# A change to a kernel

A Trainium2 kernel in Tile. Each change is traced through the code before it is run; then its result is given, and at the end why.

## The inputs

From the reference program:

~~~python
D_MODEL = 1024
BATCH = 1
SEQ = 256
DEPTH = 2
CHUNK = 64
N_A_LAYERS = DEPTH // 2
N_B_LAYERS = DEPTH - N_A_LAYERS
A_HEADS = 8
A_HEAD_K = 128
A_HEAD_V = 128
A_QK_WIDTH = A_HEADS * A_HEAD_K
A_V_WIDTH = A_HEADS * A_HEAD_V
A_CONV = 4
A_CONV_WIDTH = 2 * A_QK_WIDTH + A_V_WIDTH
A_IN_WIDTH = 2 * A_QK_WIDTH + 2 * A_V_WIDTH + 2 * A_HEADS
B_HEADS = 16
B_HEAD_DIM = 64
B_WIDTH = B_HEADS * B_HEAD_DIM
LEFT_CHUNKS = 8
BAND = (LEFT_CHUNKS + 1) * CHUNK
REL_CLIP = 256
FFN_DIM = 2816
FFN_CONV = 3
EPS = 1e-6
NEG_INF = -1e30
DEPTH_2 = 1
CTX_LEN = 256
GRID_W = 64
RET_HEADS = 4
RET_DK = 128
RET_DV = 128
RET_CHUNK = 128
RET_W = RET_HEADS * RET_DV
RET_SCALE = RET_DK ** -0.5
ATT_HEADS = 8
ATT_KV_HEADS = 2
ATT_GROUP = ATT_HEADS // ATT_KV_HEADS
ATT_HD = 64
ATT_W = ATT_HEADS * ATT_HD
ATT_SCALE = ATT_HD ** -0.5
Q_BLOCK = 128
MIX_W = RET_W + ATT_W
D_FF = 4 * D_MODEL
ROPE_BASE = 10000.0
RQ_OFF = 0
RK_OFF = RQ_OFF + RET_HEADS * RET_DK
RG_OFF = RV_OFF + RET_W
def setup_inputs(seed=0):
    out = dict(first_inputs(seed))
    for name, value in second_inputs(seed + 1).items():
        if name != "x":
            out[name + "_2"] = value
    return out
def setup_inputs(seed=0):
    import zlib
    import numpy as np
    out = dict(_drawn_inputs(seed))
    spreads = {}
    factors = {'a_out_norm': 4.377,
     'kv_norm': 8.0,
     'b_norm': 8.0,
     'b_rel_bias': 4.945,
     'f_norm': 2.922,
     'f_conv_b': 5.925,
     'final_norm': 2.784,
     'norm1_g_2': 8.0,
     'norm2_g_2': 8.0,
     'ret_gn_g_2': 8.0,
     'q_norm_g_2': 8.0,
     'k_norm_g_2': 8.0,
     'final_norm_g_2': 2.738}
    for name, (base, spread) in spreads.items():
        noise = np.random.default_rng([zlib.crc32(name.encode()), seed]).standard_normal(out[name].shape)
        drawn = base * np.exp(spread * noise) if base else spread * noise
        out[name] = jnp.asarray(drawn.astype(out[name].dtype))
    for name, factor in factors.items():
        out[name] = (out[name] * factor).astype(out[name].dtype)
    return out
~~~

## The kernel

This version passes the check below. Parts that the changes do not touch are left out, as marked.

~~~python
from contextlib import ExitStack, contextmanager
import numpy as np
import concourse.bass as bass
import concourse.tile as tile
from concourse import bacc, mybir
from concourse._compat import with_exitstack
from concourse.bass_utils import run_bass_kernel_spmd
F32 = mybir.dt.float32
F32R = mybir.dt.float32r
AF = mybir.ActivationFunctionType
ALU = mybir.AluOpType
AX = mybir.AxisListType
PSUM = bass.MemoryType.PSUM
S = 256
D = 1024
KD = 8
FF = 2816
KF = 22
FF2 = 4096
EPS = 1e-6
NVW = 1
XGN = (4, 3, 4)
# ... lines 23 to 29 stand in the diff
         "norm1", "norm2", "final2"]
COLS = {}
_off = 0
for _n, _w in [("gains", 72), ("a_conv", 96), ("a_on", 1), ("A_log", 8), ("ba_bias", 1), ("ba_sgn", 1),
               ("f_conv0", 132), ("f_conv1", 132), ("f_b0", 44), ("f_b1", 44), ("b_mod", 48),
               ("gn", 4), ("qg", 64), ("kg", 64), ("rate", 8)]:
    COLS[_n] = (_off, _w)
    _off += _w
NPAR = _off
NPAR0 = COLS["f_conv0"][0]
CMAT = ["tri", "suf", "maskM", "maskA", "lo16"]
def const_mats():
    r = np.arange(128)
    i, j = r[:, None], r[None, :]
    m = {}
    m["tri"] = (i <= j).astype(np.float32)
    m["suf"] = (i > j).astype(np.float32)
    m["maskM"] = (i > j).astype(np.float32)
    m["maskA"] = (j >= i).astype(np.float32)
    m["lo16"] = ((j // 16 % 2 == 0) & (i // 16 == j // 16 + 1)).astype(np.float32)
    return np.ascontiguousarray(np.concatenate([m[n] for n in CMAT], axis=1))
def rope_consts():
# ... lines 52 to 58 left out
    aa = np.concatenate([row[:, None] * af, col[:, None] * af], axis=-1)
# ... lines 60 to 63 left out
    tab = np.concatenate(out, axis=-1)
# ... lines 65 to 75 left out
def prep(x, a_norm, a_w_in, a_conv, a_A_log, a_dt_bias, a_out_norm, a_w_out, kv_norm, w_kv, b_norm,
# ... lines 77 to 96 left out
    d["par"] = np.ascontiguousarray(np.concatenate(parts, axis=1))
    d["cm"] = const_mats()
    d["ident"] = np.eye(128, dtype=np.float32)
# ... lines 100 to 104 left out
    d["w_a"] = units(np.concatenate([w[:, 1024:2048], w[:, 0:1024], w[:, 2048:4096]], axis=1), 256)
# ... lines 106 to 112 left out
    d["w_k"] = units(w_kv[:, :1024], 256)
    d["w_v"] = units(w_kv[:, 1024:], 256)
    d["w_q"] = units(b_w_q[0], 256)
    d["w_bo"] = units(b_w_out[0], 256)
    rb = np.full((128, 16, 384), -1e30, np.float32)
# ... lines 118 to 122 left out
    rb[:64, :, 0:64] = b0[:64, :, 0:64]
    rb[64:, :, 0:128] = b0[64:]
    rb[:64, :, 128:320] = b1[:64, :, 0:192]
    rb[64:, :, 128:384] = b1[64:]
    d["rb"] = rb
# ... lines 128 to 141 left out
def tile_kernel(ctx: ExitStack, tc: tile.TileContext, I: dict, out: bass.AP):
    nc = tc.nc
    V, A, T, G = nc.vector, nc.scalar, nc.tensor, nc.gpsimd
    tables = {AF.Silu: "silu_and_others", AF.Exp: "natural_log_exp_and_others",
              AF.Ln: "natural_log_exp_and_others"}
    state = {"set": None, "last": None}
# ... lines 148 to 150 left out
    def act(out, in_, func, **kw):
        def chain(i):
            if state["last"] is not None:
                tc.add_manual_dep(i.ins, state["last"].name, mybir.DependencyInfo(
                    mybir.DependencyClass.NoSync, mybir.DependencyReason.DATA), reason="table sets")
            state["last"] = i.ins
        name = tables.get(func)
        if name and name != state["set"]:
            chain(A.preload_act_table_set(name))
            state["set"] = name
        i = A.activation(out, in_, func, **kw)
        if name:
            chain(i)
        return i
    cst = ctx.enter_context(tc.tile_pool(name="cst", bufs=1))
    rawp = ctx.enter_context(tc.tile_pool(name="rawp", bufs=3))
    hip = ctx.enter_context(tc.tile_pool(name="hip", bufs=3))
    lop = ctx.enter_context(tc.tile_pool(name="lop", bufs=3))
    hp = ctx.enter_context(tc.tile_pool(name="hp", bufs=1))
    tp = ctx.enter_context(tc.tile_pool(name="tp", bufs=2))
    cur = {}
    pspool = ctx.enter_context(tc.tile_pool(name="ps", bufs=1, space=PSUM))
    used = {b: b for b in range(8)}
    def bank(role):
        b = min(cur["banks"][role], key=used.get)
        used[b] = max(used.values()) + 1
        return f"b{b}"
    def roles(**num):
        free = sorted(used, key=used.get)
        cur["banks"], cur["roles"] = {}, {}
        for role, (n, names) in num.items():
            cur["banks"][role], free = free[:n], free[n:]
            cur["roles"].update({name: role for name in names})
    def axp(shape, name="ax"):
        return pspool.tile(shape, F32, name=name, tag=bank(cur["roles"][name]))
    def mmp(name="mm"):
        return axp([128, 2, S], name)
# ... lines 188 to 191 left out
    def pc(name, i=0, n=1):
        o = COLS[name][0] + i
        return par0[:, o:o + n] if o < NPAR0 else par[:, o - NPAR0:o - NPAR0 + n]
# ... lines 195 to 201 left out
    modp = ctx.enter_context(tc.tile_pool(name="modp", bufs=1))
    mod = modp.tile([128, 48], F32, name="mod", tag="mod")
    modc = modp.tile([128, 16], F32, name="modc", tag="modc")
    ident = modp.tile([128, 128], F32, name="ident", tag="ident")
    def bc_mid(ap, n):
        return ap.unsqueeze(1).to_broadcast([ap.shape[0], n, ap.shape[1]])
    def wload(src, kt, c, parts=1, before=None, dve=False, site=None):
        pool = min(POOLS.get(site, 0), kt)
        raw = rawp.tile([128, kt, c], F32, name="raw", tag="raw")
        hi = hip.tile([128, kt, c], F32R, name="whi", tag="whi")
        lo = lop.tile([128, kt, c], F32R, name="wlo", tag="wlo")
        for i in range(parts):
            ks = slice(i * kt // parts, (i + 1) * kt // parts)
            if before:
                before(i)
            nc.sync.dma_start(out=raw[:, ks], in_=src.rearrange("p (k c) -> p k c", k=kt)[:, ks])
            (V.tensor_copy if dve else A.copy)(hi[:, ks], raw[:, ks])
            cut = (i + 1) * kt // parts - (pool // parts)
            for E, a, b in ((V, i * kt // parts, cut), (G, cut, (i + 1) * kt // parts)):
                if a < b:
                    E.tensor_tensor(out=lo[:, a:b], in0=raw[:, a:b], in1=hi[:, a:b], op=ALU.subtract)
        return hi, lo
    def mm3(ps, lh, ll, rh, rl, first, last):
        T.matmul(ps, lh, rh, start=first, stop=False)
        T.matmul(ps, lh, rl, start=False, stop=False)
        T.matmul(ps, ll, rh, start=False, stop=last)
    def proj_T(w, x, kt=KD, c=256):
        (wh, wl), (xh, xl) = w, x
        ps = mmp()
        for j in range(c // 128):
            for k in range(kt):
                cs = slice(j * 128, j * 128 + 128)
# ... lines 234 to 239 stand in the diff
        for k in range(KD):
            for j in range(2):
                cs = slice(j * 128, j * 128 + 128)
                mm3(pj[j], wh[:, k, cs], wl[:, k, cs], xh[:, k, :], xl[:, k, :], k == 0, k == KD - 1)
        return pj
    def proj_N(w, x):
        (wh, wl), (xh, xl) = w, x
        ps = mmp()
        for t in range(2):
            ts = slice(t * 128, t * 128 + 128)
            for k in range(KD):
                T.matmul(ps[:, t, :], xh[:, k, ts], wh[:, k, :], start=k == 0, stop=False)
                T.matmul(ps[:, t, :], xh[:, k, ts], wl[:, k, :], start=False, stop=False)
                T.matmul(ps[:, t, :], xl[:, k, ts], wh[:, k, :], start=False, stop=k == KD - 1)
        return ps
    def sumsq_add(acc, src, first, scale=None):
        n = src.shape[1]
        dst = acc if first else tp.tile([128, 2, S], F32, name="sq", tag="sq")[:, 0:n]
        if scale is None:
            act(dst, src, AF.Square)
        else:
            for j in range(n):
                act(dst[:, j, :], src[:, j, :], AF.Square, scale=scale[:, j:j + 1])
        if not first:
            V.tensor_tensor(out=acc, in0=acc, in1=dst, op=ALU.add)
    def rstd_of(ps, n, shape, tag="rstd", bufs=1, pool=None, late=False):
        y = tp.tile(shape, F32, name="ry", tag="ry" + tag, bufs=bufs)
        act(y, ps, AF.Ln, bias=epst, scale=1.0 / n)
        act(y, y, AF.Exp, scale=-0.5)
        t = (pool or tp).tile(shape, F32, name="rt", tag="rt" + tag, bufs=bufs)
        if late:
            V.tensor_scalar(out=t, in0=ps, scalar1=-0.5 / n, scalar2=-0.5 * EPS, op0=ALU.mult, op1=ALU.add)
            V.tensor_tensor(out=t, in0=t, in1=y, op=ALU.mult)
            V.tensor_tensor(out=t, in0=t, in1=y, op=ALU.mult)
            V.scalar_tensor_tensor(out=t, in0=t, scalar=1.5, in1=y, op0=ALU.add, op1=ALU.mult)
            return t
        act(t, y, AF.Square)
        V.scalar_tensor_tensor(out=t, in0=ps, scalar=n * EPS, in1=t, op0=ALU.add, op1=ALU.mult)
        V.tensor_scalar(out=t, in0=t, scalar1=-0.5 / n, scalar2=1.5, op0=ALU.mult, op1=ALU.add)
        V.tensor_tensor(out=t, in0=t, in1=y, op=ALU.mult)
        return t
    def fold(acc):
        V.tensor_tensor(out=acc[:, 0, :], in0=acc[:, 0, :], in1=acc[:, 1, :], op=ALU.add)
    def sumsq_last(acc, src, j, scale=None):
        sumsq_add(acc[:, 0:1, :], src, False, scale)
        if not j:
            fold(acc)
    def ones_sum(acc, name="ax"):
        ps = axp([128, S], name)
# ... lines 289 to 292 left out
    def sumsq(src):
        acc = tp.tile([128, 2, S], F32, name="acc", tag="acc", bufs=1)
# ... lines 295 to 298 left out
    xgp = ctx.enter_context(tc.tile_pool(name="xgp", bufs=1))
# ... lines 300 to 302 left out
    def split_gain(xg, src, gcol, ks):
        for k in ks:
            g = gcol[:, k:k + 1]
            act(xg[0][:, k, :], src[:, k, :], AF.Identity, scale=g)
            V.scalar_tensor_tensor(out=xg[1][:, k, :], in0=src[:, k, :], scalar=g,
                                   in1=xg[0][:, k, :], op0=ALU.mult, op1=ALU.subtract)
    def times_rstd(ps, rstd):
        u = tp.tile([128, 2, S], F32, name="un", tag="xn")
        if isinstance(ps, list):
            for j in range(2):
                V.tensor_tensor(out=u[:, j, :], in0=ps[j], in1=rstd, op=ALU.mult)
        else:
            V.tensor_tensor(out=u, in0=ps, in1=bc_mid(rstd, 2), op=ALU.mult)
        return u
    def split_mod(dst, src, rstd, gm, sh):
        xh, xl = dst
        for k in range(KD):
            xn = tp.tile([128, S], F32, name="xm", tag="xn")
            V.scalar_tensor_tensor(out=xn, in0=src[:, k, :], scalar=gm[:, k:k + 1], in1=rstd,
                                   op0=ALU.mult, op1=ALU.mult)
            act(xh[:, k, :], xn, AF.Identity, bias=sh[:, k:k + 1])
            V.scalar_tensor_tensor(out=xl[:, k, :], in0=xn, scalar=sh[:, k:k + 1], in1=xh[:, k, :],
                                   op0=ALU.add, op1=ALU.subtract)
        return xh, xl
    def split_norm(pool, src, rstd, gname, sfx=""):
        xh = pool.tile([128, KD, S], F32R, name="xh", tag="xh" + sfx, bufs=1)
        xl = pool.tile([128, KD, S], F32R, name="xl", tag="xl" + sfx, bufs=1)
        for p in range(4):
            xn = tp.tile([128, 2, S], F32, name="xn", tag="xn")
            for j in range(2):
                k = 2 * p + j
                V.scalar_tensor_tensor(out=xn[:, j, :], in0=src[:, k, :], scalar=gain(gname, k),
                                       in1=rstd, op0=ALU.mult, op1=ALU.mult)
            A.copy(xh[:, 2 * p:2 * p + 2, :], xn)
            (G if p < POOLS.get("X" + gname, 0) else V).tensor_tensor(out=xl[:, 2 * p:2 * p + 2, :], in0=xn, in1=xh[:, 2 * p:2 * p + 2, :],
                            op=ALU.subtract)
        return xh, xl
    def residual(h, u, ps, gate, js=(0, 1)):
# ... lines 341 to 349 left out
    def take(h, u, pj, gate, nxt, xg, acc, js=(0, 1)):
# ... lines 351 to 357 left out
    def out_start(wname, x):
        w = wload(I[wname][0], KD, 256, site=f"{wname}0")
        pj = [mmp(), mmp()]
        seen = []
        def feed(*ks):
            for k in ks:
                seen.append(k)
                for j in range(2):
                    cs = slice(j * 128, j * 128 + 128)
                    mm3(pj[j][:, j, :], w[0][:, k, cs], w[1][:, k, cs], x[0][:, k, :], x[1][:, k, :],
                        len(seen) == 1, len(seen) == KD)
            return pj
        return feed
    def out_residual(wname, x, h, gate=None, nxt=None, xg=None, first=None):
        xg = xg or xg_tiles()
        acc = tp.tile([128, 2, S], F32, name="acc", tag="acc", bufs=1)
        xh, xl = x
        if first:
            take(h, 0, first, gate, nxt, xg, acc)
        for u in range(1 if first else 0, 4):
            pj = [mmp()] * 2 if u < 3 else [mmp(), mmp()]
            wh, wl = wload(I[wname][u], KD, 256, site=f"{wname}{u}")
            for j in range(2):
                for k in range(KD):
                    cs = slice(j * 128, j * 128 + 128)
# ... lines 383 to 389 left out
    def delta(h):
# ... lines 391 to 394 left out
        with tc.tile_pool(name="dr", bufs=1, space=bass.MemoryType.DRAM) as dr, \
                tc.tile_pool(name="ph0", bufs=1) as ph, tc.tile_pool(name="ph0b", bufs=2) as pb:
            xg = xg_tiles()
# ... lines 398 to 413 left out
            rstd = rstd_fin(sumsq(h))
# ... lines 415 to 427 left out
            sm = [128, 2, 16]
# ... lines 429 to 492 left out
            kT = ph.tile([128, 8, S], F32, name="kT", tag="kT")
            qT = ph.tile([128, 8, S], F32, name="qT", tag="qT")
# ... lines 495 to 500 left out
            Pa = ph.tile(sys_, F32, name="P", tag="P")
            G.memset(Pa, 0.0)
            Xa = ph.tile([64, 16, 64], F32, name="X", tag="X")
# ... lines 504 to 507 left out
            Mt, at = {}, {}
# ... lines 509 to 511 left out
            def decays(hg, c):
                rp = axp(kv4, "rp")
                cs = slice(c * 128, c * 128 + 128)
                for hh in range(4):
                    T.matmul(rp[:, hh, :], gsel[:, hg * 4 + hh, cs], rows16[1][:, cs], start=True, stop=True)
                a = ph.tile(kv4, F32, name="at", tag=f"at{c}{hg}")
# ... lines 518 to 529 left out
            def query(u):
                ps = proj_T(wload(I["w_a"][4 + u], KD, 256, dve=True, site=f"a{4 + u}"), cur["x"])
                act(qT[:, 2 * u:2 * u + 2, :], conv4(ps, 2 * u), AF.Silu)
            def key(u):
                w = (w0, w1)[u] if u < 2 else wload(I["w_a"][u], KD, 256, site=f"a{u}")
                un = times_rstd(proj_T(w, xg), rstd)
                act(kT[:, 2 * u:2 * u + 2, :], conv4(un, 8 + 2 * u), AF.Silu)
# ... lines 537 to 581 left out
                tri_ = ph.tile([128, 16, 16], F32, name="T", tag="bar")
# ... lines 583 to 600 left out
            def inside(hg):
                for c in range(2):
                    kq = axp(kv4, "kq")
                    for hh in range(4):
                        cs = slice(c * 128, c * 128 + 128)
# ... lines 606 to 628 left out
            def upper16():
                pp = axp(blk, "pp")
# ... lines 631 to 647 left out
            def upper32():
                pp = axp(blk, "pp")
# ... lines 650 to 661 left out
            def upper64(c):
                pp = axp([64, 8, 64], "pp")
# ... lines 664 to 666 left out
            def value(u):
                ps = proj_T(vw.get(u) or wload(I["w_a"][8 + u], KD, 256, site=f"a{8 + u}"), cur["x"])
                y = conv4(ps, 16 + 2 * u)
                vs = y
                act(vs, y, AF.Silu)
                vp = axp([128, 2, 2, 128], "vp")
                for j in range(2):
                    for c in range(2):
                        T.transpose(vp[:, c, j, :], vs[:, j, c * 128:c * 128 + 128], ident)
                for j in range(2):
                    for c in range(2):
                        hd = 2 * u + j
                        act(bv[:, c, hd, :], vp[:, c, j, :], AF.Identity, scale=br[:, c, hd:hd + 1])
# ... lines 680 to 708 left out
            def normed(hg, c):
# ... lines 710 to 712 left out
                V.tensor_tensor(out=sq, in0=sq, in1=grp(qT, c, hg), op=ALU.add)
                ss = axp(kv4, "sp" if c else "op")
                T.matmul(ss, ones, sq, start=True, stop=True)
                r = tp.tile(kv4, F32, name="orr", tag="xn")
                act(r, ss, AF.Ln, bias=epsq, scale=1.0 / 128)
                act(r, r, AF.Exp, scale=-0.5)
                V.tensor_tensor(out=o, in0=o, in1=r, op=ALU.mult)
            yh = ph.tile([128, KD, S], F32R, name="yh", tag="P")
            yl = ph.tile([128, KD, S], F32R, name="yl", tag="bv")
            feeds = []
            def outputs(hg):
                for c in range(2):
                    r = at[c, hg]
                    V.scalar_tensor_tensor(out=r, in0=r, scalar=pc("a_on"), in1=grp(zs, c, hg),
                                           op0=ALU.mult, op1=ALU.mult)
                    A.copy(grp(yh, c, hg), r)
                    V.tensor_tensor(out=grp(yl, c, hg), in0=r, in1=grp(yh, c, hg), op=ALU.subtract)
                if not feeds:
                    feeds.append(out_start("w_ao", (yh, yl)))
                return feeds[0](*range(4 * hg, 4 * hg + 4))
            gp = {}
            steps.update(G=lambda u: gp.update({u: gate(u)}), S=lambda u: gated(u, gp[u]), N=normed,
                         O=lambda g: gp.update(first=outputs(g)))
            for step in LORDER.split():
                if step in steps:
                    steps[step]()
                else:
                    steps[step[0]](*[int(c) for c in step[1:]])
            return out_residual("w_ao", (yh, yl), h, nxt=gain("f_norm0", 0, 8), first=gp["first"])
    def conv_ffn(h, acc, xg, l, nxt, also, also_up, done=None):
        roles(mm=(7, ("mm",)), a=(1, ("ax",)))
        with tc.tile_pool(name=f"pf{l}", bufs=1) as ph, tc.tile_pool(name=f"pf{l}b", bufs=2) as pb:
            ps = proj_first(wload(I[f"w_up{l}"][0], KD, 256, site=f"up{l}0"), xg)
            rstd = rstd_fin(acc)
            x = split_norm(ph, h, rstd, f"f_norm{l}")
            hh_ = ph.tile([128, KF, S], F32R, name="hidh", tag="hidh")
            hl_ = ph.tile([128, KF, S], F32R, name="hidl", tag="hidl")
            for c in range(KF):
                if c:
                    ps = proj_T(wload(I[f"w_up{l}"][c], KD, 256, site=f"up{l}{c}"), xg if c < XGN[l] else x)
                if c < XGN[l]:
                    ps = times_rstd(ps, rstd)
                y = pb.tile([128, 2, S], F32, name="fy", tag="fy")
                for j in range(2):
                    ch = j * KF + c
                    act(y[:, j, :], ps[:, j, :], AF.Identity, scale=pc(f"f_conv{l}", 88 + ch),
                                 bias=pc(f"f_b{l}", ch))
                    for s in range(1, 3):
                        V.scalar_tensor_tensor(out=y[:, j, s:], in0=ps[:, j, :S - s],
                                               scalar=pc(f"f_conv{l}", (2 - s) * 44 + ch),
                                               in1=y[:, j, s:], op0=ALU.mult, op1=ALU.add)
                sg = pb.tile([128, S], F32, name="fsg", tag="fsg")
# ... lines 765 to 767 left out
                cur["at"] = A.copy(hh_[:, c, :], sg)
                E.tensor_tensor(out=hl_[:, c, :], in0=sg, in1=hh_[:, c, :], op=ALU.subtract)
                also_up(c)
            return down(f"w_dn{l}", 11, (hh_, hl_), h, nxt=nxt, also=also and (lambda i: also(ph, i)),
                        done=done)
    def down(wname, kt, x, h, gate=None, nxt=None, also=None, done=None):
        if not done:
            xg = xg_tiles() if nxt is not None else None
            acc = tp.tile([128, 2, S], F32, name="acc", tag="acc", bufs=1)
        xh, xl = x
        for u in range(4):
            pj = [mmp(), mmp()] if u in (0, 3) else [mmp()] * 2
            for i in range(4):
                j, b = (i // 2, i % 2) if u else (i % 2, i // 2)
                wh, wl = wload(I[wname][2 * (2 * u + j) + b], kt, 128, site=f"{wname}{4 * u + i}")
                if also:
                    also(4 * u + i)
                for k in range(kt):
                    kk = b * kt + k
                    mm3(pj[j][:, j, :], wh[:, k, :], wl[:, k, :], xh[:, kk, :], xl[:, kk, :],
                        kk == 0, kk == 2 * kt - 1)
                js = () if not b or u < 3 and not j else (j,) if u == 3 else (0, 1)
                if js and done:
                    residual(h, u, pj, gate, js)
                    done(2 * u + js[0], len(js))
                elif js:
                    take(h, u, pj, gate, nxt, xg, acc, js)
        return None if done else (h, acc, xg)
    def chunk_attention(h, acc, xg):
        roles(mm=(3, ("mm",)), s=(2, ("sp",)), p=(2, ("pp",)), o=(1, ("op", "ax")))
        with tc.tile_pool(name="pa", bufs=1) as ph, tc.tile_pool(name="pab", bufs=2) as pb:
            ps0 = proj_first(wload(I["w_k"][0], KD, 256, site="k0"), xg)
            rstd = rstd_fin(acc)
            rcol = ph.tile([128, 2], F32, name="rcol", tag="rcol")
            rps = axp([128, 2])
            for t in range(2):
                T.matmul(rps[:, t:t + 1], rstd[0:1, 128 * t:128 * t + 128], ones[0:1, 0:1],
                         start=True, stop=True)
            V.tensor_copy(rcol, rps)
            xq = split_norm(ph, h, rstd, "b_norm", "q")
            kT = ph.tile([128, 8, S], F32, name="kT1", tag="kT1")
            qT = ph.tile([128, 8, S], F32, name="qT1", tag="qT1")
# ... lines 810 to 884 stand in the diff
            raw = pool.tile([128, D], F32, name="mraw", tag="mraw", bufs=3)
            after(nc.sync.dma_start(out=raw, in_=I["w_mod"][j]), cur["at"])
            if j < 16:
                junk = tp.tile([128, D], mybir.dt.bfloat16, name="junk", tag="sq")
                V.scalar_tensor_tensor(out=junk, in0=raw, scalar=1.0, in1=cb["cc"], op0=ALU.mult,
                                       op1=ALU.mult, accum_out=modc[:, j:j + 1])
# ... lines 891 to 899 stand in the diff
    def mod_gain(pool, gname, m, i):
        gm = pool.tile([128, 8], F32, name="gm", tag="gm" + gname + str(i))
        V.scalar_tensor_tensor(out=gm, in0=m[:, 8 * i:8 * i + 8], scalar=1.0, in1=gain(gname, 0, 8),
                               op0=ALU.add, op1=ALU.mult)
        return gm
    cx = {}
# ... lines 906 to 911 stand in the diff
        fold(acc)
        cx["x"] = split_mod(xg_tiles(), cT, rstd_fin(acc), mod_gain(ph, "norm1", modc, 1), modc)
    def context(ph):
        cx["kT"] = ph.tile([128, 4, S], F32, name="ckT", tag="ckT")
        cx["v"] = ph.tile([128, 2, 512], F32, name="cv", tag="ckv")
        cx["kall"] = ph.tile([128, 512], F32, name="kall", tag="kall")
        cx["vall"] = ph.tile([128, 4, 128], F32, name="vall", tag="vall")
    def tok_transpose(dst, src, n, name="tt"):
        ps = axp([128, n, S], name)
        for j in range(n):
            for t in range(2):
                T.transpose(ps[:, j, t * 128:t * 128 + 128], src[:, t, j * 128:j * 128 + 128], ident)
        A.copy(dst, ps)
    def head_rstd(pool, ps, n, tag):
        sq = tp.tile([128, 2, n * 64], F32, name="hsq", tag="sq")
        act(sq, ps, AF.Square)
        ss = pool.tile([128, 2, n], F32, name="hss", tag="hss" + tag)
        V.tensor_reduce(out=ss, in_=sq.rearrange("p t (n d) -> p t n d", d=64), axis=AX.X, op=ALU.add)
        return rstd_of(ss, 64, [128, 2, n], "h" + tag)
    def rope(pool, ps, cos, sin, n, d, r=None):
# ... lines 932 to 938 left out
        o = pool.tile([128, 2, n * d], F32, name="rot", tag="rot", bufs=2)
        o4 = o.rearrange("p t (n d) -> p t n d", d=d)
        V.tensor_tensor(out=o4, in0=x, in1=cos.unsqueeze(2).to_broadcast(shp), op=ALU.mult)
        b = tp.tile(shp, F32, name="rb", tag="sq")
        hs = [128, 2, n, hf]
        V.tensor_tensor(out=b[:, :, :, 0:hf], in0=x[:, :, :, hf:d],
                        in1=sin[:, :, 0:hf].unsqueeze(2).to_broadcast(hs), op=ALU.mult)
        V.tensor_tensor(out=b[:, :, :, hf:d], in0=x[:, :, :, 0:hf],
                        in1=sin[:, :, hf:d].unsqueeze(2).to_broadcast(hs), op=ALU.mult)
        V.tensor_tensor(out=o4, in0=o4, in1=b, op=ALU.add)
        return o
    def second(h, accs, mx):
        with tc.tile_pool(name="pt", bufs=1) as ph, tc.tile_pool(name="ptb", bufs=2) as pb:
            roles(mm=(2, ("mm",)), t=(1, ("tt", "ax")), s=(2, ("sp", "rs")), p=(2, ("pp", "ro", "rt")),
# ... lines 953 to 964 left out
            gm = mod_gain(ph, "norm1", mod, 1)
            V.tensor_tensor(out=gm, in0=gm, in1=gain("final_norm", 0, 8), op=ALU.mult)
            x2 = [mx.tile([128, KD, S + 2], F32R, name=n, tag=n) for n in ("x2h", "x2l")]
            x = split_mod([t[:, :, 0:S] for t in x2], h, r2, gm, mod)
# ... lines 969 to 971 left out
            for u in range(2):
                ps = proj_N(wload(I["w_in2"][2 + u], KD, 256, site=f"c{2 + u}"), cx["x"])
                k = pb.tile([128, 2, 256], F32, name="ck", tag="rot")
                A.copy(k, ps)
                tok_transpose(cx["kT"][:, 2 * u:2 * u + 2, :], k, 2)
            for u in range(2):
                ps = proj_N(wload(I["w_in2"][4 + u], KD, 256, site=f"c{4 + u}"), cx["x"])
                A.copy(cx["v"][:, :, 256 * u:256 * u + 256], ps)
            ps = proj_N(wload(I["w_in2"][10], KD, 256, site="c10"), cx["x"])
            A.copy(cx["vall"][:, 0:2, :], ps[:, :, 128:256])
            r = head_rstd(ph, ps[:, :, 0:128], 2, "k")
            kc = pb.tile([128, 2, 2, 64], F32, name="kc", tag="rot")
            V.tensor_tensor(out=kc, in0=ps[:, :, 0:128].rearrange("p t (n d) -> p t n d", d=64),
                            in1=r.unsqueeze(3).to_broadcast([128, 2, 2, 64]), op=ALU.mult)
            kg4 = pc("kg", 0, 64).unsqueeze(1).to_broadcast([128, 4, 64])
# ... lines 987 to 991 left out
            for tab, gn in ((qtab, "qg"), (ktab, "kg")):
                for o in (0, 32):
                    V.tensor_tensor(out=tab[:, 0, :, o:o + 32], in0=acos[:, :, o:o + 32],
                                    in1=bc_mid(pc(gn, o, 32), 2), op=ALU.mult)
                    V.tensor_tensor(out=tab[:, 1, :, o:o + 32], in0=asin[:, :, o:o + 32],
                                    in1=bc_mid(pc(gn, 32 - o, 32), 2), op=ALU.mult)
# ... lines 998 to 1002 left out
            act(y, pc("rate", 0, 8), AF.Exp)
            V.tensor_scalar(out=u1, in0=y, scalar1=-1.0, scalar2=1.0, op0=ALU.mult, op1=ALU.add)
            V.scalar_tensor_tensor(out=y, in0=u1, scalar=-1.0, in1=y, op0=ALU.add, op1=ALU.add)
# ... lines 1006 to 1021 left out
            oh = xgp.tile([128, KD, S], F32R, name="oh", tag="xgh")
            ol = xgp.tile([128, KD, S], F32R, name="ol", tag="xgl")
# ... lines 1024 to 1064 left out
            def retention(hd):
# ... lines 1066 to 1074 left out
                vc = slice(128 * hd, 128 * hd + 128)
# ... lines 1076 to 1100 left out
            def attention(pr, t):
                if not t:
                    ops[pr] = axp([128, S], "op")
                op = ops[pr]
                pts = []
                for e in range(2):
                    es = slice(64 * e, 64 * e + 64)
                    sp = axp([128, 512], "sp")
                    T.matmul(sp, aqT[es, pr, 128 * t:128 * t + 128], cx["kall"][es, :],
                             start=True, stop=True)
                    mx = pb.tile([128, 1], F32, name="mx2", tag="mx2", bufs=4)
                    V.tensor_reduce(out=mx, in_=sp, axis=AX.X, op=ALU.max)
                    V.tensor_scalar(out=mx, in0=mx, scalar1=-0.125, scalar2=None, op0=ALU.mult)
                    s = pb.tile([128, 512], F32, name="s2", tag="s2", bufs=3)
                    sm = pb.tile([128, 1], F32, name="sm2", tag="sm2", bufs=4)
                    act(s, sp, AF.Exp, bias=mx, scale=0.125, accum_out=sm)
                    V.reciprocal(sm, sm)
                    V.tensor_scalar(out=s, in0=s, scalar1=sm, scalar2=None, op0=ALU.mult)
                    pp = axp([128, 4, 128], "pp")
                    for j in range(4):
                        T.transpose(pp[:, j, :], s[:, 128 * j:128 * j + 128], ident)
                    pt = pb.tile([128, 4, 128], F32, name="pt2", tag=f"pt2{e}")
                    A.copy(pt, pp)
                    pts.append(pt)
                for j in range(4):
                    for e in range(2):
                        es = slice(64 * e, 64 * e + 64)
                        T.matmul(op[es, 128 * t:128 * t + 128], cx["vall"][:, j, es], pts[e][:, j, :],
                                 start=j == 0, stop=j == 3)
                if t:
                    A.copy(oh[:, 4 + pr, :], op)
                    V.tensor_tensor(out=ol[:, 4 + pr, :], in0=op, in1=oh[:, 4 + pr, :], op=ALU.subtract)
            gm2 = mod_gain(mx, "norm2", mod, 4)
            feed = None
            run = {"D": ret_decay, "G": ret_gate, "K": ret_qk, "V": ret_v, "Q": att_q, "R": retention, "A": attention}
            for step in ORDER.split():
                if step[0] == "F":
                    feed = feed or out_start("w_o2", (oh, ol))
                    first = feed(*[int(c) for c in step[1:]])
                else:
                    att_kv() if step == "KV" else run[step[0]](*[int(c) for c in step[1:]])
            x2 = [mx.tile([128, KD, S + 2], F32R, name=n, tag=n) for n in ("x2h", "x2l")]
            sh = mod[:, 24:32].unsqueeze(2).to_broadcast([128, KD, 2])
            A.copy(x2[0][:, :, S:S + 2], sh)
            V.tensor_tensor(out=x2[1][:, :, S:S + 2], in0=sh, in1=x2[0][:, :, S:S + 2], op=ALU.subtract)
            h, acc, _ = out_residual("w_o2", (oh, ol), h, mod[:, 16:24], gm2, [t[:, :, 0:S] for t in x2], first)
            return h, acc, x2, gm2
    def mlp(h, acc, xg, gm2):
        roles(mm=(7, ("mm",)), a=(1, ("ax",)))
        with tc.tile_pool(name="pm", bufs=1) as ph:
            pj = proj_first(wload(I["w_f1"][0], KD, 256, site="f10"), xg, S + 2)
            rstd = rstd_fin(acc)
            x = split_mod(xg_tiles(), h, rstd, gm2, mod[:, 24:32])
            hh_ = ph.tile([128, 32, S], F32R, name="hidh", tag="hidh")
            hl_ = ph.tile([128, 32, S], F32R, name="hidl", tag="hidl")
            for u in range(16):
                us = slice(2 * u, 2 * u + 2)
                r = tp.tile([128, 2, S], F32, name="rl", tag="sq")
                if u < XGN[2]:
                    if u:
                        pj = proj_first(wload(I["w_f1"][u], KD, 256, site=f"f1{u}"), xg, S + 2)
                    for j in range(2):
                        b = ph.tile([128, 1], F32, name="shb", tag="shb", bufs=2)
                        V.tensor_copy(b, pj[j][:, S:S + 1])
                        V.tensor_tensor(out=r[:, j, :], in0=pj[j][:, 0:S], in1=rstd, op=ALU.mult)
                        act(r[:, j, :], r[:, j, :], AF.Relu, bias=b)
                else:
                    act(r, proj_T(wload(I["w_f1"][u], KD, 256, site=f"f1{u}"), x), AF.Relu)
                act(r, r, AF.Square)
                A.copy(hh_[:, us, :], r)
                V.tensor_tensor(out=hl_[:, us, :], in0=r, in1=hh_[:, us, :], op=ALU.subtract)
            def done(k0, n):
                ks = slice(k0, k0 + n)
                if k0 == 7:
                    act(acc[:, 1, :], h[:, 7, :], AF.Square)
                elif n == 1:
                    sumsq_last(acc, h[:, ks, :], 0)
                else:
                    sumsq_add(acc, h[:, ks, :], k0 == 0)
                for k in range(k0, k0 + n):
                    act(h[:, k, :], h[:, k, :], AF.Identity, scale=gain("final2", k))
            acc = tp.tile([128, 2, S], F32, name="acc", tag="acc", bufs=1)
            down("w_f2", 16, (hh_, hl_), h, mod[:, 40:48], done=done)
            ss = axp([128, S])
            for i in range(2):
                T.matmul(ss, ones, acc[:, i, :], start=i == 0, stop=i == 1)
            rstd = rstd_of(ss, D, [128, S], late=True)
            for p in range(4):
                us = slice(2 * p, 2 * p + 2)
                (G if p == 1 else V).tensor_tensor(out=h[:, us, :], in0=h[:, us, :], in1=bc_mid(rstd, 2), op=ALU.mult)
                nc.sync.dma_start(out=out[:, us, :], in_=h[:, us, :])
    h, acc, xg = delta(h)
    with tc.tile_pool(name="macc", bufs=1) as mp:
        cb = {}
        for n in ("c", "cc"):
# ... lines 1196 to 1204 stand in the diff
        def done(k0, n):
            hs = h[:, k0:k0 + n, :]
            for a, g in zip(accs, (None, gain("final_norm", k0, n))):
                if n > 1:
                    sumsq_add(a, hs, k0 == 0, g)
# ... lines 1210 to 1217 stand in the diff
def build(d, out_shape):
    nc = bacc.Bacc("TRN2", target_bir_lowering=False, num_devices=1)
    I = {k: nc.dram_tensor(k, v.shape, mybir.dt.from_np(v.dtype), kind="ExternalInput").ap()
         for k, v in d.items()}
    o = nc.dram_tensor("out_0_dram", out_shape, F32, kind="ExternalOutput").ap()
    with tile.TileContext(nc) as tc:
        tile_kernel(tc, I, o)
    return nc
def kernel(**inputs):
    d = prep(**{k: np.asarray(v) for k, v in inputs.items()})
    nc = build(d, (128, KD, S))
    r = run_bass_kernel_spmd(nc, [d], core_ids=[0])
    o = r.results[0]["out_0_dram"]
    return np.ascontiguousarray(o.transpose(2, 1, 0)).reshape(1, S, D)
~~~

## The check

Each version is built for the chip and then run in the instruction-level simulator with its race detector on. The run must end, and the outputs must be finite and agree with the reference within bounds. A version can fail by a data race, a semaphore race, a deadlock, NaN or inf, wrong values, a read of memory that it has not written, or a refusal by the build. The simulator fills memory that was never written with NaN and refuses most reads of bytes that still belong to an earlier tile. Tile gives a tile its slot at its first write; tiles of one tag take their slots in the order in which the code first writes them, while other ready work may be reordered; a deadlock over slots is found when the kernel is built.

## Change 1, to the kernel above

~~~diff
--- before.py
+++ after.py
@@ -23,7 +23,7 @@
 PARTS = 4
 KROLE = "rp:a,kp:z,kk:p,kq:p,vp:a"
 LORDER = "K0 T0 K1 D01 D00 K2 X T1 T2 D10 D11 K3 T3 B M00 M10 M01 M11 I Q0 Q1 Q2 Q3 J C0 V2 C1 W L1 V0 U1 V1 L3 V3 U3 L6 G0 U6 G1 G3 S0 S3 S1 u0 w0 G2 s0 u1 o0 w1 s1 v0 v1 p0 S2 N00 N01 o1 p1 O0 N10 N11 O1"
-L1ORDER = "P0 P1 P2 H0 H2 H3 H1 H5 P3 H4 F01235 H6 H7 F4 F67"
+L1UNITS = "K0 V0 K1 V1 Q0 Q1 K2 Q2 V2 K3 Q3 V3"
 POOLS = {}
 ORDER = "D0 K0 G0 V1 K1 G1 KV K2 D1 V0 R0 D2 Q0 R1 K3 A10 A11 D3 A00 A01 Q1 R2 R3 A20 A21 A30 A31 F01234567"
 GAINS = ["a_norm", "f_norm0", "f_norm1", "kv_norm", "b_norm", "final_norm",
@@ -234,6 +234,25 @@
                 mm3(ps[:, j, :], wh[:, k, cs], wl[:, k, cs], xh[:, k, :], xl[:, k, :],
                     k == 0, k == kt - 1)
         return ps
+    def steps_T(w, x, ps, c=256):
+        (wh, wl), (xh, xl) = w, x
+        for j in range(c // 128):
+            for k in range(KD):
+                cs = slice(j * 128, j * 128 + 128)
+                mm3(ps[:, j, :], wh[:, k, cs], wl[:, k, cs], xh[:, k, :], xl[:, k, :],
+                    k == 0, k == KD - 1)
+                if j + 1 < c // 128 or k + 1 < KD:
+                    yield
+    def steps_N(w, x, ps):
+        (wh, wl), (xh, xl) = w, x
+        for t in range(2):
+            ts = slice(t * 128, t * 128 + 128)
+            for k in range(KD):
+                T.matmul(ps[:, t, :], xh[:, k, ts], wh[:, k, :], start=k == 0, stop=False)
+                T.matmul(ps[:, t, :], xh[:, k, ts], wl[:, k, :], start=False, stop=False)
+                T.matmul(ps[:, t, :], xl[:, k, ts], wh[:, k, :], start=False, stop=k == KD - 1)
+                if not t or k + 1 < KD:
+                    yield
     def proj_first(w, x, n=S):
         (wh, wl), (xh, xl) = w, x
         pj = [mmp().rearrange("p a b -> p (a b)")[:, 0:n] for _ in range(2)]
@@ -810,75 +829,99 @@
             vt = ph.tile([128, 2, D], F32, name="vt", tag="vt")
             oh = ph.tile([128, KD, S], F32R, name="oh", tag="oh")
             ol = ph.tile([128, KD, S], F32R, name="ol", tag="ol")
-            def project_k(u):
+            for j in range(2):
+                V.tensor_tensor(out=kT[:, j, :], in0=ps0[j], in1=rstd, op=ALU.mult)
+            def key(u):
+                ps = mmp()
+                yield from steps_T(wload(I["w_k"][u], KD, 256, site=f"k{u}"), xg, ps)
                 for j in range(2):
-                    if not u:
-                        ps = ps0[j]
-                    elif not j:
-                        ps = proj_T(wload(I["w_k"][u], KD, 256, site=f"k{u}"), xg)
-                    cur["at"] = V.tensor_tensor(out=kT[:, 2 * u + j, :], in0=ps[:, j, :] if u else ps, in1=rstd,
-                                                op=ALU.mult)
-            def project(u):
-                ps = proj_T(wload(I["w_q"][u], KD, 256, site=f"q{u}"), xq)
-                cur["at"] = A.copy(qT[:, 2 * u:2 * u + 2, :], ps)
-                bg(1)
-                ps = proj_N(wload(I["w_v"][u], KD, 256, site=f"v{u}"), xg)
+                    V.tensor_tensor(out=kT[:, 2 * u + j, :], in0=ps[:, j, :], in1=rstd, op=ALU.mult)
+                yield
+            def query(u):
+                ps = mmp()
+                yield from steps_T(wload(I["w_q"][u], KD, 256, site=f"q{u}"), xq, ps)
+                A.copy(qT[:, 2 * u:2 * u + 2, :], ps)
+                yield
+            def value(u):
+                ps = mmp()
+                yield from steps_N(wload(I["w_v"][u], KD, 256, site=f"v{u}"), xg, ps)
                 for t in range(2):
-                    cur["at"] = act(vt[:, t, 256 * u:256 * u + 256], ps[:, t, :], AF.Identity,
-                                    scale=rcol[:, t:t + 1])
-            def heads(cn):
+                    act(vt[:, t, 256 * u:256 * u + 256], ps[:, t, :], AF.Identity, scale=rcol[:, t:t + 1])
+                yield
+            def products():
+                for step in L1UNITS.split()[1:]:
+                    yield from {"K": key, "Q": query, "V": value}[step[0]](int(step[1]))
+            stream = products()
+            def fill(n):
+                for _ in range(n):
+                    next(stream, None)
+            es = [slice(0, 64), slice(64, 128)]
+            prob = {}
+            def scores(cn):
                 rb = pb.tile([128, 2, 384], F32, name="rb", tag="rb")
                 nc.sync.dma_start(out=rb, in_=I["rb"][:, 2 * cn:2 * cn + 2, :])
-                pts = []
+                sps = [axp([128, 384], "sp") for _ in range(2)]
+                for q, n in ((0, 128), (128, 256)):
+                    for e, pr in enumerate(es):
+                        T.matmul(sps[e][:, q:q + n], qT[pr, cn, q:q + 128], kT[pr, cn, 0:n],
+                                 start=True, stop=True)
+                prob[cn] = []
                 for e in range(2):
-                    pr = slice(64 * e, 64 * e + 64)
-                    sp = axp([128, 384], "sp")
-                    T.matmul(sp[:, 0:128], qT[pr, cn, 0:128], kT[pr, cn, 0:128], start=True, stop=True)
-                    T.matmul(sp[:, 128:384], qT[pr, cn, 128:256], kT[pr, cn, :], start=True, stop=True)
-                    s = pb.tile([128, 384], F32, name="s", tag="s", bufs=3)
-                    V.scalar_tensor_tensor(out=s, in0=sp, scalar=0.125, in1=rb[:, e, :],
+                    s = pb.tile([128, 384], F32, name="s", tag="s", bufs=4)
+                    V.scalar_tensor_tensor(out=s, in0=sps[e], scalar=0.125, in1=rb[:, e, :],
                                            op0=ALU.mult, op1=ALU.add)
                     mx = pb.tile([128, 2], F32, name="mx", tag="mx", bufs=4)
-                    V.tensor_reduce(out=mx[:, 0:1], in_=s[:, 0:128], axis=AX.X, op=ALU.max)
-                    V.tensor_reduce(out=mx[:, 1:2], in_=s[:, 128:384], axis=AX.X, op=ALU.max)
-                    V.tensor_scalar(out=mx, in0=mx, scalar1=-1.0, scalar2=None, op0=ALU.mult)
                     sm = pb.tile([128, 2], F32, name="sm", tag="sm", bufs=4)
-                    act(s[:, 0:128], s[:, 0:128], AF.Exp, bias=mx[:, 0:1], accum_out=sm[:, 0:1])
-                    act(s[:, 128:384], s[:, 128:384], AF.Exp, bias=mx[:, 1:2],
-                                 accum_out=sm[:, 1:2])
+                    for i, c in enumerate((slice(0, 128), slice(128, 384))):
+                        V.tensor_reduce(out=mx[:, i:i + 1], in_=s[:, c], axis=AX.X, op=ALU.max, negate=True)
+                        act(s[:, c], s[:, c], AF.Exp, bias=mx[:, i:i + 1], accum_out=sm[:, i:i + 1])
                     V.reciprocal(sm, sm)
-                    V.tensor_scalar(out=s[:, 0:128], in0=s[:, 0:128], scalar1=sm[:, 0:1], scalar2=None,
-                                    op0=ALU.mult)
-                    V.tensor_scalar(out=s[:, 128:384], in0=s[:, 128:384], scalar1=sm[:, 1:2], scalar2=None,
-                                    op0=ALU.mult)
+                    for i, c in enumerate((slice(0, 128), slice(128, 384))):
+                        V.tensor_scalar(out=s[:, c], in0=s[:, c], scalar1=sm[:, i:i + 1], scalar2=None,
+                                        op0=ALU.mult)
+                    prob[cn].append(s)
+            pts = {}
+            def transposed(cn):
+                pts[cn] = []
+                for e in range(2):
                     pp = axp([128, 384], "pp")
                     for j in range(3):
-                        T.transpose(pp[:, 128 * j:128 * j + 128], s[:, 128 * j:128 * j + 128], ident)
+                        T.transpose(pp[:, 128 * j:128 * j + 128], prob[cn][e][:, 128 * j:128 * j + 128], ident)
                     pt = pb.tile([128, 384], F32, name="pt", tag=f"pt{e}")
                     A.copy(pt, pp)
-                    pts.append(pt)
+                    pts[cn].append(pt)
+            def weighted(cn):
                 op = axp([128, S], "op")
-                for e in range(2):
-                    pr = slice(64 * e, 64 * e + 64)
-                    vc = slice(cn * 128 + 64 * e, cn * 128 + 64 * e + 64)
-                    T.matmul(op[pr, 0:128], vt[:, 0, vc], pts[e][:, 0:128], start=True, stop=True)
-                    T.matmul(op[pr, 128:256], vt[:, 0, vc], pts[e][:, 128:256], start=True, stop=False)
-                    T.matmul(op[pr, 128:256], vt[:, 1, vc], pts[e][:, 256:384], start=False, stop=True)
-                cur["at"] = A.copy(oh[:, cn, :], op)
+                for q, t, c, first, last in ((0, 0, 0, True, True), (128, 0, 128, True, False),
+                                             (128, 1, 256, False, True)):
+                    for e, pr in enumerate(es):
+                        vc = slice(cn * 128 + 64 * e, cn * 128 + 64 * e + 64)
+                        T.matmul(op[pr, q:q + 128], vt[:, t, vc], pts[cn][e][:, c:c + 128],
+                                 start=first, stop=last)
+                A.copy(oh[:, cn, :], op)
                 V.tensor_tensor(out=ol[:, cn, :], in0=op, in1=oh[:, cn, :], op=ALU.subtract)
-            for u in range(4):
-                project_k(u)
-            feed = None
-            for step in L1ORDER.split():
-                n = [int(c) for c in step[1:]]
-                if step[0] == "P":
-                    project(*n)
-                elif step[0] == "H":
-                    heads(*n)
-                    bg(1 - n[0] % 2)
-                else:
-                    feed = feed or out_start("w_bo", (oh, ol))
-                    first = feed(*n)
+            with tc.manual_schedule(engines={mybir.EngineType.PE}):
+                fill(64)
+                feed = None
+                for n in range(8):
+                    scores(n)
+                    if n == 7:
+                        feed = out_start("w_bo", (oh, ol))
+                        feed(0, 1, 2, 3, 4)
+                    else:
+                        fill(5)
+                    if n:
+                        transposed(n - 1)
+                        feed(5) if feed else fill(4)
+                        weighted(n - 1)
+                    else:
+                        fill(4)
+                    if n < 7:
+                        fill(7)
+                transposed(7)
+                feed(6)
+                weighted(7)
+                first = feed(7)
             return out_residual("w_bo", (oh, ol), h, nxt=gain("f_norm1", 0, 8), first=first)
     def modulation(pool, cb, order):
         for j in order:
@@ -891,9 +934,6 @@
             V.scalar_tensor_tensor(out=raw, in0=raw, scalar=1.0, in1=cb["c"], op0=ALU.mult,
                                    op1=ALU.mult, accum_out=mod[:, j:j + 1])
             yield
-    def mod_end():
-        V.tensor_tensor(out=modc, in0=modc, in1=pc("b_mod", 0, 16), op=ALU.add)
-        V.tensor_tensor(out=mod, in0=mod, in1=pc("b_mod", 0, 48), op=ALU.add)
     def bg(n):
         for _ in range(n):
             next(cur["bg"], None)
@@ -906,6 +946,7 @@
     def context_split(ph):
         cT = ph.tile([128, KD, S], F32, name="cT", tag="xh")
         nc.sync.dma_start(out=cT, in_=I["ctxT"])
+        V.tensor_tensor(out=modc, in0=modc, in1=pc("b_mod", 0, 16), op=ALU.add)
         acc = ph.tile([128, 2, S], F32, name="cacc", tag="cacc")
         for p in range(4):
             sumsq_add(acc, cT[:, 2 * p:2 * p + 2, :], p == 0)
@@ -1196,9 +1237,9 @@
             cb[n] = mp.tile([128, D], F32, name=n + "b", tag=n + "b")
             nc.sync.dma_start(out=cb[n], in_=I[n + "b"])
             act(cb[n], cb[n], AF.Silu)
-        cur["bg"] = modulation(mp, cb, [*range(16, 34), *range(0, 16), *range(34, 48)])
+        cur["bg"] = modulation(mp, cb, [*range(16, 32), *range(0, 9), *range(32, 44), *range(9, 16), *range(44, 48)])
         h, acc, xg = conv_ffn(h, acc, xg, 0, gain("kv_norm", 0, 8),
-                              lambda ph, i: bg(i % 2), lambda i: bg(i < 18))
+                              lambda ph, i: bg(i > 1 and i % 3 != 2), lambda i: bg(i < 16))
         h, acc, xg = chunk_attention(h, acc, xg)
         nx = ctx.enter_context(tc.tile_pool(name="nx", bufs=1, side="right"))
         accs = [p.tile([128, 2, S], F32, name="acc", tag="acc", bufs=1) for p in (tp, nx)]
@@ -1210,8 +1251,9 @@
                 else:
                     sumsq_last(a, hs, k0 % 2, g)
         conv_ffn(h, acc, xg, 1, None,
-                             lambda ph, i: (mod_end(), context_split(ph)) if i == 6 else None,
-                             lambda i: bg(i < 18), done)
+                             lambda ph, i: context_split(ph) if i == 9 else bg(i < 7 or i > 11),
+                             lambda i: bg(i < 12), done)
+        V.tensor_tensor(out=mod, in0=mod, in1=pc("b_mod", 0, 48), op=ALU.add)
     with tc.tile_pool(name="mx", bufs=1) as mx:
         h, acc, xg, gm2 = second(h, accs, mx)
         mlp(h, acc, xg, gm2)
~~~

### Trace

1. The hunks in order.
 - `L1ORDER` gives way to `L1UNITS`, 12 units.
 - `steps_T` and `steps_N` are generators that write one `mm` bank per unit.
 - `chunk_attention` gets `key`, `query`, `value`, `products`, `fill`, `scores`, `transposed`, `weighted` and a PE `manual_schedule`. It touches banks mm(3), s(2), p(2), o(1) and tags rb, s (3 to 4 buffers), mx, sm and pt.
 - `mod_end` goes; its `modc` add moves into `context_split`, and its `mod` add goes after the second `conv_ffn`.
 - The `modulation` order and the `bg` counts change, and `context_split` moves from i == 6 to i == 9.

2. Does `fill` run each unit before its reader? `steps_T` has 2 x 8 = 16 trips and yields on 15; the unit yields once more after its copy, so 16. `steps_N` gives the same. `[1:]` drops K0, leaving V0 K1 V1 Q0 Q1 K2 Q2 V2 K3 Q3 V3: 11 x 16 = 176. The loop makes 64, then 5+4+7 = 16 for n = 0, and 16 for each of n = 1..6: 64 + 7*16 = 176. The last call runs V3's two `act` writes before its yield.

3. Readers of kT and qT. K0 is written by the two `V.tensor_tensor(out=kT[:, j, :], in0=ps0[j]...)`. After `fill(64)` V0, K1, V1 and Q0 exist. `scores(0)` and `scores(1)` need kT and qT 0, 1: K0, Q0. `scores(2)` comes after 96 steps, with Q1 and K2 done; it needs Q1, K1. `scores(4)` comes after 128, with Q2 and V2 done; it needs Q2, K2. `scores(6)` comes after 160, with K3 and Q3 done. `weighted(4)` in n = 5 needs V2, present. `weighted(6)` in n = 7 needs V3, present at 176. No read precedes its writer.

4. Does `feed` read an `oh` slice too early? At n = 7, `feed(0, 1, 2, 3, 4)` follows `weighted(5)` of n = 6, so slices 0 to 5 exist. `feed(5)` reads slice 5. `weighted(6)` then precedes `feed(6)`, and `weighted(7)` precedes `feed(7)`. `len(seen)` goes 5, 6, 7, 8, so start falls on the first and stop on the last, and pj is returned complete.

5. Can slots deadlock with PE held to written order? Tag s: `scores(n)` makes two tiles, read last by `transposed(n)`, which comes after `scores(n+1)` and before `scores(n+2)`. Four live tiles need four buffers, and `bufs=4` supplies them; three would have failed. mx and sm die inside `scores`, pt0 and pt1 are consumed by the next `weighted`, and rb has two slots. Weights: one unit is open at a time, so one set of raw/whi/wlo is held. w_bo stays held from n = 7, with no `wload` before `out_residual`. No first write waits for a reader later in the code.

6. Do the mm banks suffice? ps0's two banks are read before any fill. Each unit takes one bank. `out_start` takes two of three, after V3 has closed, and its groups stay open while other writes go to p and o. In `out_residual`, `take` on `first` precedes u = 1, which takes the third bank; later units reuse released ones. That holds.

7. Is the interleaving by e a PSUM hazard? In `scores`, e = 0 contracts over partitions 0:64 and e = 1 over 64:128, which are different row tiles. The Trainium skill's page on PSUM says two row tiles writing one bank at once collide. Here `sps = [axp([128, 384], "sp") for _ in range(2)]` takes two tags out of two banks, one per e, so no bank holds both. In `weighted` both contract over 128 partitions and write op[0:64] and op[64:128]: column tiles, different quadrants, which that page allows in one bank.

8. Are accumulate bits lost in `weighted`? For e = 0: q = 0 starts and stops, q = 128 starts (clearing bits of quadrants 0 and 1, when columns 0:128 are already complete), then the third adds with start False. Between them only e = 1 writes, in quadrants 2 and 3, so the partial sum keeps its bits. In the units, j = 0 closes before j = 1 starts in the same bank, and work interleaved between yields goes to other banks.

9. Softmax. `negate=True` replaces the multiply by -1.0, so mx is the negated maximum if the flag negates the result; the skill does not describe this argument. Columns 0:128 and 128:384 each have their own mx and sm column, written before use. `V.reciprocal(sm, sm)` follows both accumulators. The Exp chain stays in written order.

10. The modulation counts. Layer 0: 16 calls from `i < 16` take j 16..31. In `down`, i = 3,4,6,7,9,10,12,13,15 gives 9 calls, taking 0..8. Layer 1: 12 calls take 32..43; i = 0..6 gives 7 calls, taking 9..15; i = 12..15 gives 4, taking 44..47. Sum 48. `context_split` at i = 9 finds all 16 `modc` columns written, adds the bias, then uses `modc` only. `mod` gets its bias after all 48 columns, still before `second`. The junk tile shares tag sq, and each sq tile is finished with before the next is written.

11. `context_split` later: cT takes tag xh of that `ph`, whose last readers are the up projections. `xg_tiles()` replaces xg, read only for c < 3. Since `done` is given, `down` makes no xg of its own. `cur["at"]` is no longer set in attention, but no `bg` runs there, and layer 1 sets it before `also_up`.

12. Space, since s grows by 1536 bytes in attention. pa: 5*8192 + 16384 + 32 = 57376. pab: 6144 + 6144 + 6144 + 256 = 18688. macc: 8192 + 12288 = 20480. raw/hi/lo: 73728. h: 8192. tp: about 12288 (sq, xn, acc, two rstd tiles). xgp: about 16384. modp: 768. par, ones and eps: about 3500. Sum about 211400, against about 208 KiB. It fits narrowly; several allocation lines are left out, so the total cannot be closed exactly.

13. Forecast: counts 176, 8 and 48 all close. The riskiest new access is the interleaved row-tile writing in `scores`, closed by the two separate sp banks; the four-deep s ring is closed by `bufs=4`. What remains is the tight SBUF total, `manual_schedule` and the unlisted builder argument `negate`. A pass is the likelier result, with a build refusal next.

Verdict before the run: it passes the check (chance of passing: 80 in 100).

### Result

The version passed the check.

## Why change 1 passed

A near version read memory that it had not written, or went out of bounds:

~~~text
RuntimeError: Attempt to read data for sbuf tensor qT1_4700 (id: 427) accessed memory that's potentially conflicting with
  - hidh_2404 (line 765, id: 212)
~~~

From that version to this one:

~~~diff
--- before.py
+++ after.py
@@ -242,5 +242,6 @@
                 mm3(ps[:, j, :], wh[:, k, cs], wl[:, k, cs], xh[:, k, :], xl[:, k, :],
                     k == 0, k == KD - 1)
-                yield
+                if j + 1 < c // 128 or k + 1 < KD:
+                    yield
     def steps_N(w, x, ps):
         (wh, wl), (xh, xl) = w, x
@@ -251,5 +252,6 @@
                 T.matmul(ps[:, t, :], xh[:, k, ts], wl[:, k, :], start=False, stop=False)
                 T.matmul(ps[:, t, :], xl[:, k, ts], wh[:, k, :], start=False, stop=k == KD - 1)
-                yield
+                if not t or k + 1 < KD:
+                    yield
     def proj_first(w, x, n=S):
         (wh, wl), (xh, xl) = w, x
@@ -835,8 +837,10 @@
                 for j in range(2):
                     V.tensor_tensor(out=kT[:, 2 * u + j, :], in0=ps[:, j, :], in1=rstd, op=ALU.mult)
+                yield
             def query(u):
                 ps = mmp()
                 yield from steps_T(wload(I["w_q"][u], KD, 256, site=f"q{u}"), xq, ps)
                 A.copy(qT[:, 2 * u:2 * u + 2, :], ps)
+                yield
             def value(u):
                 ps = mmp()
@@ -844,4 +848,5 @@
                 for t in range(2):
                     act(vt[:, t, 256 * u:256 * u + 256], ps[:, t, :], AF.Identity, scale=rcol[:, t:t + 1])
+                yield
             def products():
                 for step in L1UNITS.split()[1:]:
~~~

The easiest place to break is the generator boundary. A reader must be written after the copy that fills its tile, and that copy runs only when `next` moves past the last matmul step.

`steps_T` yields 15 times because of `if j + 1 < c // 128 or k + 1 < KD:`. `query` then runs `A.copy(qT[:, 2 * u:2 * u + 2, :], ps)` before its own `yield`. Sixteen calls therefore finish a unit with its copy. `fill(64)` completes V0, K1, V1 and Q0, and `scores(0)` reads a written qT.

The near version yielded after all 16 steps and had no yield after the copy. Its 64th call stopped after Q0's last matmul, so `scores(0)` was emitted before the copy. Its read of `qT1` then met bytes still belonging to `hidh`, as the message says; Q0 is the likely unit, since the message names none. By the same count, Q3's copy would fall on call 161, after `scores(6)` at 160, and V3's `act` writes on call 177 of 176 would never be emitted (not run).

The rule comes from the code and the message: the emission order of Python fixes which write a read depends on. Holding PE to written order supplies no missing write.

On a chip. No chip run of this version is shown, and a pass in the simulator leaves that open.

The trace in hindsight. Steps 2 and 3 decided it: 15 yields plus one after the copy, 64 + 7 x 16 = 176, and every unit finished before its reader. Those counts recount correctly, as do the 9, 12, 7 and 4 `bg` calls.

Step 5 is false in "three would have failed". With three buffers the fourth `s` would wait for `transposed(n)`, which PE reaches before `scores(n+2)` and without needing that fourth tile. The printed order shows no cycle (not run), so `bufs=4` is not shown to be what prevents a deadlock.

Step 9 guessed the effect of `negate=True`, and step 12 rested partly on left-out allocations. The pass settles both for the checker, along with the acceptance of `manual_schedule`.

To carry over. When matmul units become generators advanced by fixed counts, count the `next` calls up to and including the copy that follows the last matmul, then compare that with the first reader and with the total number of calls.
